# Streaming of the experts' down-projection weights moved from the sync engine's program to the scalar engine's, with the scalar block loop split by expert

A Trainium2 kernel in raw Bass, reviewed for correctness before it was run.

## The reference

~~~python
import jax
import jax.numpy as jnp
from jax import lax
import numpy as np
D_MODEL = 1024
BATCH = 1
SEQ = 256
DEPTH = 1
CHUNK = 64
D_MIX = D_MODEL
D_CONV = D_MIX // 2
D_LRU = D_MIX - D_CONV
CONV_GROUPS = 8
LRU_HEADS = 8
LRU_HEAD_DIM = D_LRU // LRU_HEADS
SHORT_CONV_WIDTH = 3
LRU_CONV_WIDTH = 4
LRU_C = 8.0
IN_COLS = 3 * D_CONV + 2 * D_LRU
N_EXPERTS = 32
TOP_K = 4
D_EXPERT = D_MODEL
SWIGLU_LIMIT = 7.0
SWIGLU_ALPHA = 1.702
EXPERT_BLOCK = 256
LN_EPS = 1e-5
DEEPNORM_ALPHA = (2.0 * DEPTH) ** 0.25
DEEPNORM_BETA = (8.0 * DEPTH) ** -0.25
kernel_name = "hybrid_conv_rglru_moe_deepnorm"
def _layer_norm(x, g, b):
    xf = x.astype(jnp.float32)
    mu = jnp.mean(xf, axis=-1, keepdims=True)
    var = jnp.mean(jnp.square(xf - mu), axis=-1, keepdims=True)
    return ((xf - mu) * lax.rsqrt(var + LN_EPS) * g.astype(jnp.float32) + b.astype(jnp.float32)).astype(x.dtype)
def _causal_depthwise_conv(u, w):
    k = w.shape[0]
    return lax.conv_general_dilated(
        u, w[:, None, :].astype(u.dtype), window_strides=(1,), padding=[(k - 1, 0)],
        dimension_numbers=('NWC', 'WIO', 'NWC'), feature_group_count=u.shape[-1])
def _linear_recurrence_combine(left, right):
    a_l, b_l = left
    a_r, b_r = right
    return a_l * a_r, a_r * b_l + b_r
def _rg_lru(u, w_r, b_r, w_i, b_i, lam):
    bsz, seq, width = u.shape
    uh = u.reshape(bsz, seq, LRU_HEADS, LRU_HEAD_DIM)
    r = jax.nn.sigmoid((jnp.einsum('bshi,hij->bshj', uh, w_r).reshape(bsz, seq, width) + b_r).astype(jnp.float32))
    i = jax.nn.sigmoid((jnp.einsum('bshi,hij->bshj', uh, w_i).reshape(bsz, seq, width) + b_i).astype(jnp.float32))
    log_a = -LRU_C * r * jax.nn.softplus(-lam.astype(jnp.float32))
    a = jnp.exp(log_a)
    b = jnp.sqrt(-jnp.expm1(2.0 * log_a)) * (i * u.astype(jnp.float32))
    _, h = lax.associative_scan(_linear_recurrence_combine, (a, b), axis=1)
    return h.astype(u.dtype)
def _mixer(x, w_in, conv_w, lru_conv_w, lru_conv_b, w_rgate, b_rgate, w_igate, b_igate, lru_lambda, w_out):
    proj = jnp.einsum('bsd,dc->bsc', x, w_in)
    c_b, c_c, c_h, r_x, r_g = jnp.split(
        proj, [D_CONV, 2 * D_CONV, 3 * D_CONV, 3 * D_CONV + D_LRU], axis=-1)
    y_conv = c_b * _causal_depthwise_conv(c_c * c_h, conv_w)
    u = _causal_depthwise_conv(r_x, lru_conv_w) + lru_conv_b
    y_lru = _rg_lru(u, w_rgate, b_rgate, w_igate, b_igate, lru_lambda) * jax.nn.gelu(r_g)
    mix = jnp.concatenate([y_conv, y_lru], axis=-1)
    return jnp.einsum('bsc,cd->bsd', mix, w_out)
def _moe(x, w_router, b_router, w_gu, b_gu, w_dn, b_dn):
    bsz, seq, d = x.shape
    n_tok = bsz * seq
    n_assign = n_tok * TOP_K
    n_blocks = -(-n_assign // EXPERT_BLOCK) + N_EXPERTS
    xt = x.reshape(n_tok, d)
    logits = (xt @ w_router + b_router).astype(jnp.float32)
    top_v, top_e = lax.top_k(logits, TOP_K)
    gates = jax.nn.softmax(top_v, axis=-1).astype(x.dtype)
    flat_e = top_e.reshape(-1)
    order = jnp.argsort(flat_e)
    e_sorted = flat_e[order]
    counts = jnp.bincount(flat_e, length=N_EXPERTS)
    padded = (counts + EXPERT_BLOCK - 1) // EXPERT_BLOCK * EXPERT_BLOCK
    pad_end = jnp.cumsum(padded)
    pad_start = pad_end - padded
    grp_start = jnp.cumsum(counts) - counts
    dest = pad_start[e_sorted] + jnp.arange(n_assign) - grp_start[e_sorted]
    x_pad = jnp.zeros((n_blocks * EXPERT_BLOCK, d), x.dtype).at[dest].set(xt[order // TOP_K])
    block_e = jnp.minimum(
        jnp.searchsorted(pad_end, jnp.arange(n_blocks) * EXPERT_BLOCK, side='right'), N_EXPERTS - 1)
    def expert_block(args):
        xb, e = args
        h = xb @ w_gu[e] + b_gu[e]
        h_glu = jnp.minimum(h[:, :D_EXPERT], SWIGLU_LIMIT)
        h_lin = jnp.clip(h[:, D_EXPERT:], -SWIGLU_LIMIT, SWIGLU_LIMIT)
        act = h_glu * jax.nn.sigmoid(SWIGLU_ALPHA * h_glu) * (h_lin + 1.0)
        return act @ w_dn[e] + b_dn[e]
    y_pad = lax.map(expert_block, (x_pad.reshape(n_blocks, EXPERT_BLOCK, d), block_e))
    y_pad = y_pad.reshape(n_blocks * EXPERT_BLOCK, d)
    slot = jnp.zeros((n_assign,), dest.dtype).at[order].set(dest)
    y = y_pad[slot].reshape(n_tok, TOP_K, d)
    return jnp.einsum('tkd,tk->td', y, gates).reshape(bsz, seq, d)
def setup_inputs(seed: int = 0) -> dict:
    key = jax.random.key(seed)
    ks = jax.random.split(key, 22)
    f32 = jnp.float32
    nrm = lambda k, shape, s: jax.random.normal(k, shape, f32) * s
    u = jax.random.uniform(ks[11], (DEPTH, D_LRU), f32, minval=0.9, maxval=0.999)
    s = u ** (1.0 / LRU_C)
    lru_lambda = jnp.log(s) - jnp.log1p(-s)
    return {
        "x": nrm(ks[0], (BATCH, SEQ, D_MODEL), 1.0),
        "w_in": nrm(ks[1], (DEPTH, D_MODEL, IN_COLS), D_MODEL ** -0.5),
        "conv_w": nrm(ks[2], (DEPTH, SHORT_CONV_WIDTH, D_CONV), SHORT_CONV_WIDTH ** -0.5),
        "lru_conv_w": nrm(ks[3], (DEPTH, LRU_CONV_WIDTH, D_LRU), LRU_CONV_WIDTH ** -0.5),
        "lru_conv_b": nrm(ks[4], (DEPTH, D_LRU), 0.01),
        "w_rgate": nrm(ks[5], (DEPTH, LRU_HEADS, LRU_HEAD_DIM, LRU_HEAD_DIM), LRU_HEAD_DIM ** -0.5),
        "b_rgate": nrm(ks[6], (DEPTH, D_LRU), 0.01),
        "w_igate": nrm(ks[7], (DEPTH, LRU_HEADS, LRU_HEAD_DIM, LRU_HEAD_DIM), LRU_HEAD_DIM ** -0.5),
        "b_igate": nrm(ks[8], (DEPTH, D_LRU), 0.01),
        "lru_lambda": lru_lambda,
        "w_out": nrm(ks[9], (DEPTH, D_MIX, D_MODEL), D_MIX ** -0.5 * DEEPNORM_BETA),
        "ln1_g": 1.0 + nrm(ks[10], (DEPTH, D_MODEL), 0.02),
        "ln1_b": nrm(ks[12], (DEPTH, D_MODEL), 0.02),
        "w_router": nrm(ks[13], (DEPTH, D_MODEL, N_EXPERTS), D_MODEL ** -0.5),
        "b_router": nrm(ks[14], (DEPTH, N_EXPERTS), 0.01),
        "w_gate_up": nrm(ks[15], (DEPTH, N_EXPERTS, D_MODEL, 2 * D_EXPERT), D_MODEL ** -0.5),
        "b_gate_up": nrm(ks[16], (DEPTH, N_EXPERTS, 2 * D_EXPERT), 0.01),
        "w_down": nrm(ks[17], (DEPTH, N_EXPERTS, D_EXPERT, D_MODEL), D_EXPERT ** -0.5 * DEEPNORM_BETA),
        "b_down": nrm(ks[18], (DEPTH, N_EXPERTS, D_MODEL), 0.01),
        "ln2_g": 1.0 + nrm(ks[19], (DEPTH, D_MODEL), 0.02),
        "ln2_b": nrm(ks[20], (DEPTH, D_MODEL), 0.02),
    }
def reference(x, w_in, conv_w, lru_conv_w, lru_conv_b, w_rgate, b_rgate, w_igate, b_igate, lru_lambda,
              w_out, ln1_g, ln1_b, w_router, b_router, w_gate_up, b_gate_up, w_down, b_down, ln2_g, ln2_b):
    for l in range(DEPTH):
        mixed = _mixer(x, w_in[l], conv_w[l], lru_conv_w[l], lru_conv_b[l], w_rgate[l], b_rgate[l],
                       w_igate[l], b_igate[l], lru_lambda[l], w_out[l])
        x = _layer_norm(DEEPNORM_ALPHA * x + mixed, ln1_g[l], ln1_b[l])
        ffn = _moe(x, w_router[l], b_router[l], w_gate_up[l], b_gate_up[l], w_down[l], b_down[l])
        x = _layer_norm(DEEPNORM_ALPHA * x + ffn, ln2_g[l], ln2_b[l])
    return x
_drawn_inputs = setup_inputs
def setup_inputs(seed=0):
    import zlib
    import numpy as np
    out = dict(_drawn_inputs(seed))
    spreads = {}
    factors = {'lru_conv_b': 3.111,
     'b_rgate': 64.0,
     'b_igate': 44.491,
     'b_router': 3.451,
     'b_gate_up': 8.0,
     'b_down': 8.0,
     'ln2_g': 8.054,
     'ln2_b': 8.37}
    for name, (base, spread) in spreads.items():
        noise = np.random.default_rng([zlib.crc32(name.encode()), seed]).standard_normal(out[name].shape)
        drawn = base * np.exp(spread * noise) if base else spread * noise
        out[name] = jnp.asarray(drawn.astype(out[name].dtype))
    for name, factor in factors.items():
        out[name] = (out[name] * factor).astype(out[name].dtype)
    return out
~~~

## The kernel before

This version passed the check below.

Parts that the change does not touch are left out, as marked.

~~~python
from contextlib import ExitStack
import concourse.bass as bass
from concourse import mybir
F32 = mybir.dt.float32
BF16 = mybir.dt.bfloat16
I32 = mybir.dt.int32
U32 = mybir.dt.uint32
ALU = mybir.AluOpType
ACT = mybir.ActivationFunctionType
AX = mybir.AxisListType
P = 128
SLOTS = 32
GROUPS = P // SLOTS
LRU_C = 8.0
SWIGLU_LIMIT = 7.0
SWIGLU_ALPHA = 1.702
LN_EPS = 1e-5
TOP_K = 4
GELU_IN = 2.0 * (2.0 / 3.141592653589793) ** 0.5
GELU_CUBE = 0.044715
TINY = 1e-35
def trunk(nc, x, w_in, conv_w, lru_conv_w, lru_conv_b, w_rgate, b_rgate, w_igate, b_igate, lru_lambda, w_out,
          ln1_g, ln1_b, w_router, b_router, w_gate_up, b_gate_up, w_down, b_down, ln2_g, ln2_b, out):
    SEQ, D = x.shape[1], x.shape[2]
    KT = D // P
    TH = SEQ // P
    C = D // 2
    CT = C // P
    E = w_router.shape[2]
    F = w_down.shape[2]
    HD = w_rgate.shape[2]
    CW = conv_w.shape[1]
    LW = lru_conv_w.shape[1]
    alpha = (2.0 * x.shape[0]) ** 0.25
    assert (SEQ, D, E, F) == (256, 1024, 32, 1024) and 2 * HD == P
    QF = F // GROUPS
    MAXB = TOP_K * SEQ // SLOTS + E
    GC = 4
    DC = 2
    GK = KT // GC
    PIECE = 512
    RX, RG, CC, CH, CB = range(5)
    COLS = {RX: 3 * C, RG: 3 * C + C, CC: C, CH: 2 * C, CB: 0}
    with ExitStack() as ctx:
        def sb(name, shape, dt=F32):
            return ctx.enter_context(nc.sbuf_tensor(name, shape, dt))
        def sem(name):
            return ctx.enter_context(nc.semaphore(name))
        gu_buf = sb("gu_buf", [P, 2, KT, 2 * F])
        dn_buf = sb("dn_buf", [P, DC, GROUPS, D])
        xs = sb("xs", [P, TH, D])
        turned = sb("turned", [P, KT, SEQ])
# ... lines 53 to 59 left out
        ones_bf = sb("ones_bf", [P, P], BF16)
        block_base = sb("block_base", [P, MAXB + 1])
        part_iota = sb("part_iota", [P, 1])
        b_rout = sb("b_rout", [P, E])
# ... lines 64 to 75 left out
        small = sb("small", [P, 384])
        bounds = sb("bounds", [1, E + 1], I32)
        expert_of = sb("expert_of", [1, P], I32)
        w_piece = gu_buf[:, 1].rearrange("p (s a) (b n) -> p s (a b) n", s=4, n=PIECE)
        piece_slot = {RX: 0, RG: 1, CC: 2, CH: 3, CB: 0}
        w_out_v = gu_buf[:, 1, 2:6].rearrange("p a (b n) -> p (a b) n", n=D)
        scratch = dn_buf[:].rearrange("p m j n -> p (m j n)")
        at = [0]
        def take(n):
# ... lines 85 to 97 left out
        mix_v = mix[:].rearrange("p k t -> p (k t)")
        y_sb = mix_v[:, 0:D]
        b_dn = mix_v[0:E, D:2 * D]
        b_gu = turned_v[:, 0:2 * QF]
        gates_t = turned_v[0:E, 2 * QF:2 * QF + SEQ]
        dn_extra = [late[:, 0, :], late[:, 1, :], mix_v[:, D:2 * D], turned_v[:, D:2 * D]]
        ident_v = ident[:].rearrange("p (j e) -> p j e", j=GROUPS)
        sel_bf = bias_sel[:].rearrange("p j s -> p (j s)")[:, 0:E].bitcast(BF16).rearrange("p (h e) -> p h e", h=TH)
        prm = small[:, 0:64]
        N_PRM = CT * (LW + CW + 4)
        off_lw, off_cw, off_lb, off_br, off_bi, off_lam = [CT * v for v in (0, LW, LW + CW, LW + CW + 1, LW + CW + 2, LW + CW + 3)]
        ps = ctx.enter_context(nc.psum_tensor("ps", [P, 8, 512], F32))
        HB, Y0, Y1, TB = 4, 5, 6, 7
        def half(bank, n):
            return ps[:, bank, 256 * n:256 * n + 256]
        S = {n: sem(n) for n in (
            "x_in0", "x_in1", "params_in", "matrices_in", "router_in", "wout_in0", "wout_in1", "ln1_in", "ln2_in", "bgu_in", "bdn_in", "extra_in", "stored",
            "ident_ok", "consts", "params_zero", "matrices_zero", "closed_zero",
            "params_ps", "params_ok", "xt_ps", "xt_act", "xt_dve", "proj", "rx_sb", "rg_sb", "cc_sb", "u_ok", "lam_ok", "lam_sig",
            "softplus_ok", "gates_ps", "gate_sb", "tanh_ok", "tanh_kept", "sqrt_ok", "gelu_in", "gelu_sig", "ch_used",
            "mix_lru", "mix_conv", "lru_out_ps", "out_ps",
            "var_ok", "centred", "rstd_ok", "x1_ok", "x1t_ps", "x1t_act", "x1t_dve", "lpart_ps", "lpart_sb", "logits_ps", "exp_in", "exp_ok",
            "gates_ok", "gates_t_ps", "gates_t_ok", "sel_ok", "rank_ps", "closed_ok", "closed_ps", "bounds_ok",
            "onehot0", "rows0_ps", "rows0_sb", "rows0_t_ps",
            "rows_t_ok", "sel_bias", "h_ps", "onehot_ok", "y0_sb", "y1_sb", "back_sb", "rows_ps", "gated_ok", "back_ps", "act_ok",
            "act_t_ps", "rows_sb", "rows_t_ps", "act_t_sb", "y0_ps", "y_ps", "glu_ok", "lin_ok", "scaled_ok", "sig_ok",
            "acc_done", "fin_var", "fin_centred", "fin_rstd", "fin_ok", "dve_link", "pool_link")}
        w_in_s = [sem(f"w_in{i}") for i in range(5)]
        rx2_in = sem("rx2_in")
        gu_in = [[sem(f"gu_in{b}{c}") for c in range(GC)] for b in range(2)]
        dn_in = [sem(f"dn_in{c}") for c in range(DC)]
        gu_used = [sem(f"gu_used{c}") for c in range(GC - 1)] + [S["h_ps"]]
        dn_used = [sem("dn_used0"), S["y_ps"]]
        gu_src = w_gate_up[0].rearrange("e (k p) n -> e p k n", p=P)
        dn_src = w_down[0].rearrange("e (j m p) n -> e m p j n", p=P, m=DC)
        w_in_src = w_in[0].rearrange("(k p) n -> p k n", p=P)
        w_out_src = w_out[0].rearrange("(k p) n -> p k n", p=P)
        x_src = x[0].rearrange("(h p) d -> p h d", p=P)
        out_dst = out[0].rearrange("(h p) d -> p h d", p=P)
        block = ctx.enter_context(nc.Block())
        @block.sync
        def _(sp):
            def load_gu(e, b, c):
                return sp.dma_start(gu_buf[:, b, GK * c:GK * (c + 1), :], gu_src[e][:, GK * c:GK * (c + 1), :]).then_inc(gu_in[b][c], 16)
            def load_dn(e, c):
                return sp.dma_start(dn_buf[:, c], dn_src[e, c]).then_inc(dn_in[c], 16)
            for h in range(TH):
                sp.dma_start(xs[:, h, :], x_src[:, h, :]).then_inc(S[f"x_in{h}"], 16)
            sp.wait_ge(S["params_zero"], 1)
            row = 0
            for src, n in ((lru_conv_w[0].rearrange("k (i p) -> (k i) p", p=P), LW), (conv_w[0].rearrange("k (i p) -> (k i) p", p=P), CW),
                           (lru_conv_b[0].rearrange("(i p) -> i p", p=P), 1), (b_rgate[0].rearrange("(i p) -> i p", p=P), 1),
                           (b_igate[0].rearrange("(i p) -> i p", p=P), 1), (lru_lambda[0].rearrange("(i p) -> i p", p=P), 1)):
                sp.dma_start(params_in[row:row + n * CT, :], src).then_inc(S["params_in"], 16)
                row += n * CT
            half_p = PIECE // 2
            sp.dma_start(w_piece[:, piece_slot[RX], :, 0:half_p], w_in_src[:, :, COLS[RX]:COLS[RX] + half_p]).then_inc(w_in_s[RX], 16)
            sp.dma_start(w_piece[:, piece_slot[RX], :, half_p:], w_in_src[:, :, COLS[RX] + half_p:COLS[RX] + PIECE]).then_inc(rx2_in, 16)
            for i in (RG, CC, CH):
                sp.dma_start(w_piece[:, piece_slot[i]], w_in_src[:, :, COLS[i]:COLS[i] + PIECE]).then_inc(w_in_s[i], 16)
            sp.wait_ge(S["proj"], 1)
            sp.dma_start(w_piece[:, piece_slot[CB]], w_in_src[:, :, COLS[CB]:COLS[CB] + PIECE]).then_inc(w_in_s[CB], 16)
            for c in range(2):
                load_gu(0, 0, c)
            sp.wait_ge(S["proj"], 2)
            sp.dma_start(w_out_v[:, 0:CT], w_out_src[:, CT:KT]).then_inc(S["wout_in0"], 16)
            for c in range(2, GC):
                load_gu(0, 0, c)
            sp.wait_ge(S["gates_ps"], 2)
            sp.dma_start(late[:, 0, :], ln1_g[0:1, :].to_broadcast([P, D])).then_inc(S["ln1_in"], 16)
            sp.dma_start(late[:, 1, :], ln1_b[0:1, :].to_broadcast([P, D])).then_inc(S["ln1_in"], 16)
            sp.wait_ge(S["proj"], 3)
            sp.dma_start(w_out_v[:, CT:KT], w_out_src[:, 0:CT]).then_inc(S["wout_in1"], 16)
            sp.wait_ge(S["proj"], 4)
            load_gu(1, 1, 3)
            sp.wait_ge(S["proj"], 5)
            load_gu(1, 1, 0)
            bias_src = b_gate_up[0].rearrange("e (two j n) -> j e two n", two=2, j=GROUPS)
            for j in range(GROUPS):
                sp.dma_start(b_gu[E * j:E * (j + 1), :].rearrange("p (two n) -> p two n", two=2), bias_src[j]).then_inc(S["bgu_in"], 16)
            def load_extra(j):
                sp.dma_start(dn_extra[j], dn_src[1, 0][:, j, :]).then_inc(S["extra_in"], 16)
            load_extra(3)
            sp.wait_ge(S["mix_lru"], 1)
            sp.wait_ge(S["mix_conv"], 2)
            for c in range(DC):
                load_dn(0, c)
            sp.wait_ge(S["lru_out_ps"], 1)
            load_gu(1, 1, 1)
            sp.wait_ge(S["out_ps"], 2 * TH)
            load_gu(1, 1, 2)
            sp.wait_ge(S["x1_ok"], 2 * TH)
            load_extra(0)
            load_extra(1)
            sp.wait_ge(S["lpart_ps"], 1)
            load_extra(2)
            sp.wait_ge(S["bounds_ok"], 1)
            def blocks_before(e):
                return sp.value_load(bounds[0:1, bass.ds(e, 1)], min_val=1, max_val=MAXB)
            def stream_gu(e, b):
                used = blocks_before(e - 1)
                for c in range(GC):
                    sp.wait_ge(gu_used[c], used)
                    sp.dma_start(gu_buf[:, b, GK * c:GK * (c + 1), :],
                                 gu_src[bass.ds(e, 1)].rearrange("o p k n -> p (o k) n")[:, GK * c:GK * (c + 1), :]).then_inc(gu_in[b][c], 16)
            def stream_dn_chunk(e, c, used):
                sp.wait_ge(dn_used[c], used)
                sp.dma_start(dn_buf[:, c], dn_src[bass.ds(e, 1), c].rearrange("o p j n -> p (o j) n")).then_inc(dn_in[c], 16)
            def stream_dn(e):
                used = blocks_before(e)
                for c in range(DC):
                    stream_dn_chunk(e, c, used)
            stream_gu(2, 0)
            after_0 = blocks_before(1)
            stream_dn_chunk(1, 1, after_0)
            stream_dn_chunk(2, 0, after_0)
            stream_dn_chunk(2, 1, blocks_before(2))
            sp.dma_start(b_dn, b_down[0]).then_inc(S["bdn_in"], 16)
            stream_gu(3, 1)
            with sp.Fori(2, E // 2) as pair:
                stream_dn(pair * 2 - 1)
                stream_gu(pair * 2, 0)
                stream_dn(pair * 2)
                stream_gu(pair * 2 + 1, 1)
            stream_dn(E - 1)
            sp.dma_start(late[:, 0, :], ln2_g[0:1, :].to_broadcast([P, D])).then_inc(S["ln2_in"], 16)
            sp.dma_start(late[:, 1, :], ln2_b[0:1, :].to_broadcast([P, D])).then_inc(S["ln2_in"], 16)
            for h in range(TH):
                for c in range(2):
                    sp.wait_ge(S["fin_ok"], 2 * h + c + 1)
                    sp.dma_start(out_dst[:, h, 512 * c:512 * c + 512], xs[:, h, 512 * c:512 * c + 512]).then_inc(S["stored"], 16)
            sp.wait_ge(S["stored"], 16 * 2 * TH)
        @block.gpsimd
        def _(pool):
            links = [0]
            def link(ins):
                links[0] += 1
                ins.then_inc(S["pool_link"], 1)
                pool.wait_ge(S["pool_link"], links[0])
            nc.gpsimd.memset(params_in, 0.0).then_inc(S["params_zero"], 1)
            link(nc.gpsimd.memset(ident[:], 0.0))
            nc.gpsimd.affine_select(out=ident[:], in_=ident[:], compare_op=ALU.not_equal, fill=1.0, base=0,
                                    pattern=[[-1, P]], channel_multiplier=1).then_inc(S["ident_ok"], 1)
            nc.gpsimd.memset(late[:, 0, 0:CT * P], 0.0).then_inc(S["matrices_zero"], 1)
            nc.gpsimd.memset(late[:, 1, 0:CT * P], 0.0).then_inc(S["matrices_zero"], 1)
            nc.gpsimd.iota(slot_iota[:], pattern=[[0, GROUPS], [1, SLOTS]], base=0, channel_multiplier=0,
                           allow_small_or_imprecise_dtypes=True)
            nc.gpsimd.iota(block_base[:], pattern=[[SLOTS, MAXB + 1]], base=0, channel_multiplier=0,
                           allow_small_or_imprecise_dtypes=True)
            nc.gpsimd.iota(part_iota[:], pattern=[[0, 1]], base=0, channel_multiplier=1,
                           allow_small_or_imprecise_dtypes=True)
            link(nc.gpsimd.memset(gated[:, 0, :], 1.0))
            link(nc.gpsimd.affine_select(out=gated[:, 1, :], in_=gated[:, 0, :], compare_op=ALU.is_gt, fill=0.0, base=0,
                                         pattern=[[1, P]], channel_multiplier=-1))
            nc.gpsimd.tensor_copy(before[:], gated[:, 1, :])
            nc.gpsimd.tensor_copy(ones_bf[:], gated[:, 0, :])
            pool.wait_ge(S["ident_ok"], 1)
            nc.gpsimd.tensor_scalar(scaled_ident, ident[:], alpha, None, ALU.mult)
            nc.gpsimd.memset(closed, 0.0).then_inc(S["closed_zero"], 1)
            nc.gpsimd.memset(small[:, 380:382], -0.5).then_inc(S["consts"], 1)
            nc.gpsimd.memset(back[:], 0.0).then_inc(S["back_sb"], 1)
            for h in range(TH):
                pool.wait_ge(S["var_ok"], h + 1)
                nc.gpsimd.tensor_tensor(small[:, 374 + h:375 + h], small[:, 370 + h:371 + h], small[:, 380:381], ALU.pow).then_inc(S["rstd_ok"], 1)
            pool.wait_ge(S["lpart_ps"], 1)
            nc.gpsimd.memset(y_sb[:, 0:512], 0.0).then_inc(S["y0_sb"], 1)
            nc.gpsimd.memset(y_sb[:, 512:D], 0.0).then_inc(S["y1_sb"], 1)
            for h in range(TH):
                pool.wait_ge(S["fin_var"], h + 1)
                nc.gpsimd.tensor_tensor(small[:, 374 + h:375 + h], small[:, 370 + h:371 + h], small[:, 380:381], ALU.pow).then_inc(S["fin_rstd"], 1)
        @block.scalar
        def _(act):
            for b in (0, 2):
                act.wait_ge(S["xt_ps"], b + 1)
                nc.scalar.copy(turned[:, 2 * b:2 * b + 2, :], ps[:, b, :].rearrange("p (k t) -> p k t", k=2)).then_inc(S["xt_act"], 1)
            act.wait_ge(S["matrices_zero"], 2)
            for dst, src in ((wr_bd, w_rgate), (wi_bd, w_igate)):
                heads = src[0].rearrange("(i two) r c -> two r i c", two=2)
                for s in range(2):
                    act.dma_start(dst[HD * s:HD * (s + 1), :, HD * s:HD * (s + 1)], heads[s]).then_inc(S["matrices_in"], 16)
            act.dma_start(wr[:], w_router[0].rearrange("(k p) e -> p k e", p=P)).then_inc(S["router_in"], 16)
            act.dma_start(b_rout[:], b_router[0:1, :].to_broadcast([P, E])).then_inc(S["router_in"], 16)
            act.wait_ge(S["lam_ok"], 1)
            nc.scalar.activation(small[:, 80:84], small[:, 76:80], ACT.Sigmoid).then_inc(S["lam_sig"], 1)
            act.wait_ge(S["proj"], 1)
            for b in range(2):
                nc.scalar.copy(rx[:, 2 * b:2 * b + 2, LW - 1:], ps[:, 4 + b, :].rearrange("p (i t) -> p i t", i=2)).then_inc(S["rx_sb"], 1)
            act.wait_ge(S["proj"], 2)
            for b in range(2):
                nc.scalar.copy(gel[:, 2 * b:2 * b + 2, :], ps[:, 6 + b, :].rearrange("p (i t) -> p i t", i=2)).then_inc(S["rg_sb"], 1)
            for n, (dst, off) in enumerate(((rgate, off_br), (igate, off_bi))):
                act.wait_ge(S["gates_ps"], n + 1)
                act.wait_ge(S["params_ok"], 1)
                for i in range(CT):
                    nc.scalar.activation(dst[:, i, :], half(4 + 2 * n + i // 2, i % 2), ACT.Sigmoid,
                                         bias=prm[:, off + i:off + i + 1]).then_inc(S["gate_sb"], 1)
            act.wait_ge(S["softplus_ok"], 1)
            act.wait_ge(S["gate_sb"], CT)
            for i in range(CT):
                nc.scalar.activation(rgate[:, i, :], rgate[:, i, :], ACT.Tanh, scale=small[:, 64 + i:65 + i]).then_inc(S["tanh_ok"], 1)
            act.wait_ge(S["gelu_in"], 1)
            nc.scalar.activation(gel2, gel2, ACT.Sigmoid, scale=GELU_IN).then_inc(S["gelu_sig"], 1)
            act.wait_ge(S["tanh_kept"], 1)
            nc.scalar.activation(rgate, rgate, ACT.Sqrt).then_inc(S["sqrt_ok"], 1)
            act.wait_ge(S["proj"], 3)
            for b in range(2):
                nc.scalar.copy(cv[:, 2 * b:2 * b + 2, CW - 1:], ps[:, b, :].rearrange("p (i t) -> p i t", i=2)).then_inc(S["cc_sb"], 1)
            for n in range(3):
                act.wait_ge(S["x1t_ps"], n + 1)
                nc.scalar.copy(x1t[:, n // 2, CT * (n % 2):CT * (n % 2 + 1), :],
                               ps[:, 4 + n, :].rearrange("p (k t) -> p k t", k=CT)).then_inc(S["x1t_act"], 1)
            act.wait_ge(S["lpart_ps"], 1)
            nc.scalar.copy(glu[:], half(HB, 0)).then_inc(S["lpart_sb"], 1)
            act.wait_ge(S["exp_in"], 1)
            nc.scalar.activation(small[:, 128:192], small[:, 64:128], ACT.Sigmoid).then_inc(S["exp_ok"], 1)
            act.wait_ge(S["rows0_ps"], 1)
            nc.scalar.copy(rows[:], half(Y0, 0)).then_inc(S["rows0_sb"], 1)
            act.wait_ge(S["rows0_t_ps"], 1)
            nc.scalar.copy(rows_t[:], half(Y0, 0).rearrange("p (b s) -> p b s", b=2)).then_inc(S["rows_t_ok"], 1)
            act.wait_ge(S["gates_t_ps"], 1)
            nc.scalar.copy(gates_t, ps[0:E, TB, 0:SEQ]).then_inc(S["gates_t_ok"], 1)
            act.wait_ge(S["bounds_ok"], 1)
            n_blocks = act.value_load(bounds[0:1, E:E + 1], min_val=1, max_val=MAXB)
            with act.Fori(0, n_blocks) as g:
                now = g + 1
                act.wait_ge(S["glu_ok"], now)
                nc.scalar.activation(sig[:], glu[:], ACT.Sigmoid, scale=SWIGLU_ALPHA).then_inc(S["sig_ok"], 1)
                act.wait_ge(S["rows_ps"], now)
                nc.scalar.copy(rows[:], half(Y0, 0)).then_inc(S["rows_sb"], 1)
                act.wait_ge(S["back_ps"], now)
                nc.scalar.copy(back[:], half(Y1, 0)).then_inc(S["back_sb"], 1)
                act.wait_ge(S["rows_t_ps"], now)
                nc.scalar.copy(rows_t[:], half(HB, 0).rearrange("p (b s) -> p b s", b=2)).then_inc(S["rows_t_ok"], 1)
                act.wait_ge(S["y0_ps"], now)
                nc.scalar.copy(y_sb[:, 0:512], ps[:, Y0, :]).then_inc(S["y0_sb"], 1)
        @block.vector
        def _(dve):
            V = nc.vector
            links = [0]
            def link(ins):
                links[0] += 1
                ins.then_inc(S["dve_link"], 1)
                dve.wait_ge(S["dve_link"], links[0])
            V.memset(rx[:, :, 0:LW - 1], 0.0)
            V.memset(cv[:, :, 0:CW - 1], 0.0)
            for b in (1, 3):
                dve.wait_ge(S["xt_ps"], b + 1)
                V.tensor_copy(turned[:, 2 * b:2 * b + 2, :], ps[:, b, :].rearrange("p (k t) -> p k t", k=2)).then_inc(S["xt_dve"], 1)
            dve.wait_ge(S["params_ps"], 1)
            V.tensor_copy(prm, ps[:, TB, 0:64]).then_inc(S["params_ok"], 1)
            dve.wait_ge(S["consts"], 1)
            V.tensor_reduce(stack_ident[:], ident[:].rearrange("p (j e) -> p e j", e=E), AX.X, ALU.add)
            lam = prm[:, off_lam:off_lam + CT]
            t = [small[:, 72 + CT * i:72 + CT * (i + 1)] for i in range(6)]
            dve.wait_ge(S["params_ok"], 1)
            link(V.tensor_scalar(t[0], lam, -1.0, None, ALU.mult))
            link(V.tensor_tensor(t[1], t[0], lam, ALU.min))
            V.tensor_scalar(t[5], t[0], 0.0, None, ALU.max).then_inc(S["lam_ok"], 1)
            dve.wait_ge(S["lam_sig"], 1)
            link(V.tensor_scalar(t[3], t[2], -1.0, 2.0, ALU.mult, ALU.add))
            link(V.reciprocal(t[4], t[3]))
            link(V.tensor_tensor(t[0], t[2], t[4], ALU.mult))
            link(V.tensor_tensor(t[1], t[0], t[0], ALU.mult))
            link(V.memset(t[3], 1.0 / 17))
            for n in range(7, -1, -1):
                link(V.tensor_tensor(t[4], t[3], t[1], ALU.mult))
                link(V.tensor_scalar(t[3], t[4], 1.0 / (2 * n + 1), None, ALU.add))
            link(V.scalar_tensor_tensor(t[2], t[0], 2.0, t[3], ALU.mult, ALU.mult))
            link(V.tensor_tensor(t[4], t[2], t[5], ALU.add))
            V.tensor_scalar(small[:, 64:64 + CT], t[4], LRU_C / 2, None, ALU.mult).then_inc(S["softplus_ok"], 1)
            for b in range(2):
                dve.wait_ge(S["rx_sb"], b + 1)
                for k in range(LW - 1, -1, -1):
                    for i in (2 * b, 2 * b + 1):
                        w = prm[:, off_lw + CT * k + i:off_lw + CT * k + i + 1]
                        if k == LW - 1:
                            ins = V.tensor_scalar(u[:, i, :], rx[:, i, k:k + SEQ], w, prm[:, off_lb + i:off_lb + i + 1], ALU.mult, ALU.add)
                        else:
                            ins = V.scalar_tensor_tensor(u[:, i, :], rx[:, i, k:k + SEQ], w, u[:, i, :], ALU.mult, ALU.add)
                    if k:
                        link(ins)
                ins.then_inc(S["u_ok"], 1)
            dve.wait_ge(S["rg_sb"], 2)
            dve.wait_ge(S["u_ok"], 2)
            link(V.tensor_tensor(gel2, gel, gel, ALU.mult))
            link(V.tensor_scalar(gel2, gel2, GELU_CUBE, 1.0, ALU.mult, ALU.add))
            V.tensor_tensor(gel2, gel2, gel, ALU.mult).then_inc(S["gelu_in"], 1)
            dve.wait_ge(S["tanh_ok"], CT)
            link(V.tensor_scalar(rec, rgate, 1.0, None, ALU.add))
            V.tensor_scalar(rgate, rgate, TINY, None, ALU.max).then_inc(S["tanh_kept"], 1)
            link(V.reciprocal(rec, rec))
            dve.wait_ge(S["gate_sb"], 2 * CT)
            link(V.tensor_tensor(igate, igate, u, ALU.mult))
            dve.wait_ge(S["sqrt_ok"], 1)
            link(V.scalar_tensor_tensor(rgate, rgate, 2.0, rec, ALU.mult, ALU.mult))
            link(V.tensor_tensor(igate, igate, rgate, ALU.mult))
            link(V.tensor_scalar(rec, rec, 2.0, -1.0, ALU.mult, ALU.add))
            for i in range(CT):
                ins = V.tensor_tensor_scan(u[:, i, :], rec[:, i, :], igate[:, i, :], 0.0, ALU.mult, ALU.add)
            link(ins)
            dve.wait_ge(S["gelu_sig"], 1)
            link(V.tensor_tensor(gel, gel, gel2, ALU.mult))
            V.tensor_tensor(mix[:, CT:KT, :], u, gel, ALU.mult).then_inc(S["mix_lru"], 1)
            dve.wait_ge(S["proj"], 4)
            dve.wait_ge(S["cc_sb"], 2)
            for b in range(2):
                V.tensor_tensor(cv[:, 2 * b:2 * b + 2, CW - 1:], cv[:, 2 * b:2 * b + 2, CW - 1:],
                                ps[:, 2 + b, :].rearrange("p (i t) -> p i t", i=2), ALU.mult).then_inc(S["ch_used"], 1)
            dve.wait_ge(S["ch_used"], 2)
            for k in range(CW):
                for i in range(CT):
                    w = prm[:, off_cw + CT * k + i:off_cw + CT * k + i + 1]
                    if k == 0:
                        ins = V.tensor_scalar(mix[:, i, :], cv[:, i, k:k + SEQ], w, None, ALU.mult)
                    else:
                        ins = V.scalar_tensor_tensor(mix[:, i, :], cv[:, i, k:k + SEQ], w, mix[:, i, :], ALU.mult, ALU.add)
                link(ins)
            dve.wait_ge(S["proj"], 5)
            for b in range(2):
                V.tensor_tensor(mix[:, 2 * b:2 * b + 2, :], mix[:, 2 * b:2 * b + 2, :],
                                ps[:, 4 + b, :].rearrange("p (i t) -> p i t", i=2), ALU.mult).then_inc(S["mix_conv"], 1)
            stats = small[:, 336:360].rearrange("p (h c s) -> p h c s", h=TH, c=2)
            mv = small[:, 360:364].rearrange("p (h s) -> p h s", h=TH)
            def norm_stats(h, c):
                return V.bn_stats(stats[:, h, c, :], ps[:, 2 * h + c, :])
            def norm_variance(h, var_sem):
                link(V.bn_aggr(mv[:, h, :], stats[:, h, :, :]))
                V.tensor_scalar(small[:, 370 + h:371 + h], mv[:, h, 1:2], LN_EPS, None, ALU.add).then_inc(var_sem, 1)
            def normalise(chunks, centred_sem, rstd_sem, done_sem):
                for n in range(len(chunks) + 1):
                    if n < len(chunks):
                        h, c = chunks[n]
                        v = ps[:, 2 * h + c, :]
                        V.scalar_tensor_tensor(v, v, mv[:, h, 0:1], late[:, 0, 512 * c:512 * c + 512], ALU.subtract, ALU.mult).then_inc(centred_sem, 1)
                    if n:
                        h, c = chunks[n - 1]
                        dve.wait_ge(centred_sem, 2 * h + c + 1)
                        dve.wait_ge(rstd_sem, h + 1)
                        V.scalar_tensor_tensor(xs[:, h, 512 * c:512 * c + 512], ps[:, 2 * h + c, :], small[:, 374 + h:375 + h],
                                               late[:, 1, 512 * c:512 * c + 512], ALU.mult, ALU.add).then_inc(done_sem, 1)
            dve.wait_ge(S["ln1_in"], 32)
# ... lines 439 to 492 left out
            V.memset(zero, 0.0)
            V.memset(bounds[:, 0:1], 0)
            link(V.tensor_scalar(nb_s, nb_i, SLOTS.bit_length() - 1, None, ALU.logical_shift_right))
            link(V.tensor_copy(nb, nb_s))
            link(V.tensor_tensor_scan(ends, nb, zero, 0.0, ALU.add, ALU.add))
            V.tensor_copy(bounds[0:1, 1:E + 1], ends[0:1, :]).then_inc(S["bounds_ok"], 1)
            link(V.tensor_scalar(small[:, 96:128], ends, part_iota[:], None, ALU.is_le))
            dve.wait_ge(S["closed_zero"], 1)
# ... lines 501 to 517 left out
            dve.wait_ge(S["rows0_ps"], 1)
            n_blocks = dve.value_load(bounds[0:1, E:E + 1], min_val=1, max_val=MAXB)
            with dve.Fori(0, n_blocks) as g:
                now = g + 1
                e = dve.value_load(expert_of[0:1, bass.ds(g, 1)], min_val=0, max_val=E - 1)
                e_next = dve.value_load(expert_of[0:1, bass.ds(now, 1)], min_val=0, max_val=E - 1)
                for h in range(TH):
                    ins = V.tensor_scalar(gated[:, h, :], onehot[:, h].rearrange("p j s -> p (j s)"), gates[:, h, bass.ds(e, 1)], None, ALU.mult)
                ins.then_inc(S["gated_ok"], 1)
                dve.wait_ge(S["gated_ok"], now)
                pick(block_base[:, bass.ds(now, 1)], lambda h: places[:, h, bass.ds(e_next, 1)]).then_inc(S["onehot_ok"], 1)
                dve.wait_ge(S["h_ps"], now)
                V.tensor_scalar(glu[:], half(HB, 0), SWIGLU_LIMIT, None, ALU.min).then_inc(S["glu_ok"], 1)
# ... lines 531 to 535 left out
                V.tensor_tensor(lin[:], lin[:], sig[:], ALU.mult).then_inc(S["act_ok"], 1)
                V.tensor_copy(bias_sel[:], ident_v[:, :, bass.ds(e_next, 1)].to_broadcast([P, GROUPS, SLOTS])).then_inc(S["sel_bias"], 1)
                dve.wait_ge(S["act_t_ps"], now)
                V.tensor_copy(act_t[:], half(TB, 0).rearrange("p (b s) -> p b s", b=2)).then_inc(S["act_t_sb"], 1)
                dve.wait_ge(S["y_ps"], now)
                V.tensor_copy(y_sb[:, 512:D], ps[:, Y1, :]).then_inc(S["y1_sb"], 1)
            dve.wait_ge(S["ln2_in"], 32)
# ... lines 543 to 551 left out
        def _(pe):
            T = nc.tensor
# ... lines 554 to 676 left out
            def turn_gates():
# ... lines 678 to 680 left out
                ins.then_inc(S["gates_t_ps"], 1)
            def expert_block(now, after, b, loads, down, first=False):
                pe.wait_ge(S["rows_t_ok"], now)
                for c in range(GC):
# ... lines 685 to 691 left out
                    if c < GC - 1:
                        ins.then_inc(gu_used[c], 1)
                    if first and c == 1:
                        turn_gates()
                pe.wait_ge(S["sel_bias"], now)
# ... lines 697 to 712 left out
                pe.wait_ge(S["act_t_sb"], now)
                for m in range(DC):
                    landed, count, weights = down[m]
                    pe.wait_ge(landed, count)
                    for c in range(2):
                        if m == 0 and c == 1:
                            pe.wait_ge(S["back_sb"], after)
                        for j in range(GROUPS):
                            ins = T.matmul(ps[SLOTS * j:SLOTS * (j + 1), Y0 + c, :], act_t[:, m, SLOTS * j:SLOTS * (j + 1)],
                                           weights[j][:, 512 * c:512 * c + 512], start=(m == 0), stop=(m == DC - 1))
                        if m == DC - 1 and c == 0:
                            ins.then_inc(S["y0_ps"], 1)
                    if m == 0:
                        ins.then_inc(dn_used[0], 1)
                ins.then_inc(S["y_ps"], 1)
            def down_at(m, count):
                return dn_in[m], count, [dn_buf[:, m, j, :] for j in range(GROUPS)]
            def expert(e, b, loads, down):
                first = pe.value_load(bounds[0:1, bass.ds(e, 1)], min_val=1, max_val=MAXB - 1)
                end = pe.value_load(bounds[0:1, bass.ds(e + 1, 1)], min_val=1, max_val=MAXB)
                with pe.Fori(first, end) as g:
                    expert_block(g + 1, g + 2, b, loads, down)
            down_0 = [down_at(m, 16) for m in range(DC)]
            expert_block(1, 2, 0, 16, down_0, first=True)
            pe.wait_ge(S["bounds_ok"], 1)
            end = pe.value_load(bounds[0:1, 1:2], min_val=1, max_val=MAXB)
            with pe.If(end > 1):
                with pe.Fori(1, end) as g:
                    expert_block(g + 1, g + 2, 0, 16, down_0)
            expert(1, 1, 16, [(S["extra_in"], 16 * GROUPS, dn_extra), down_at(1, 32)])
            def pair_of_experts(pair):
                for b in range(2):
                    e = pair * 2 + b
                    expert(e, b, (pair + 1) * 16, [down_at(0, e * 16), down_at(1, (e + 1) * 16)])
            with pe.Fori(1, E // 2 - 1) as pair:
                pair_of_experts(pair)
            pe.wait_ge(S["bdn_in"], 16)
            pe.wait_ge(S["gates_t_ok"], 1)
            for h in range(TH):
                for c in range(2):
                    T.matmul(ps[:, 2 * h + c, :], gates_t[:, P * h:P * (h + 1)], b_dn[:, 512 * c:512 * c + 512],
                             start=False, stop=False, skip_group_check=True)
            with pe.Fori(E // 2 - 1, E // 2) as pair:
                pair_of_experts(pair)
            n_blocks = pe.value_load(bounds[0:1, E:E + 1], min_val=1, max_val=MAXB)
            pe.wait_ge(S["y0_sb"], n_blocks + 1)
            pe.wait_ge(S["back_sb"], n_blocks + 1)
            for c in range(2):
                if c:
                    pe.wait_ge(S["y1_sb"], n_blocks + 1)
                for ins in combine(c):
                    ins.then_inc(S["acc_done"], 1)
_INS = ["x", "w_in", "conv_w", "lru_conv_w", "lru_conv_b", "w_rgate", "b_rgate", "w_igate", "b_igate", "lru_lambda", "w_out",
        "ln1_g", "ln1_b", "w_router", "b_router", "w_gate_up", "b_gate_up", "w_down", "b_down", "ln2_g", "ln2_b"]
def kernel(**inputs):
    import numpy as _np
    import concourse.bacc as _bacc
    from concourse.bass_utils import run_bass_kernel_spmd as _run
    nc = _bacc.Bacc("TRN2", target_bir_lowering=False, num_devices=1)
    arrays, args = {}, []
    for name in _INS:
        a = _np.ascontiguousarray(inputs[name])
        arrays[f"in_{name}_dram"] = a
        args.append(nc.dram_tensor(f"in_{name}_dram", a.shape, mybir.dt.from_np(a.dtype), kind="ExternalInput").ap())
    shape = _np.shape(inputs["x"])
    args.append(nc.dram_tensor("out_0_dram", shape, F32, kind="ExternalOutput").ap())
# ... lines 779 to 782 left out
~~~

## The change

The sync queue carried both weight streams, so a gate-up load could sit behind a wait for a down-projection buffer, and the reverse. The change leaves the gate-up stream on the sync engine and issues the down-projection loads from the scalar engine. The scalar engine's loop over blocks is split into one loop per expert, so that after an expert's last block it waits for `y_ps` and then fetches the next expert's two chunks into `dn_buf`. Counts on `dn_in` and the tensor engine's program stay as they were.

~~~diff
--- before.py
+++ after.py
@@ -199,28 +199,14 @@
                 for c in range(GC):
                     sp.wait_ge(gu_used[c], used)
                     sp.dma_start(gu_buf[:, b, GK * c:GK * (c + 1), :],
                                  gu_src[bass.ds(e, 1)].rearrange("o p k n -> p (o k) n")[:, GK * c:GK * (c + 1), :]).then_inc(gu_in[b][c], 16)
-            def stream_dn_chunk(e, c, used):
-                sp.wait_ge(dn_used[c], used)
-                sp.dma_start(dn_buf[:, c], dn_src[bass.ds(e, 1), c].rearrange("o p j n -> p (o j) n")).then_inc(dn_in[c], 16)
-            def stream_dn(e):
-                used = blocks_before(e)
-                for c in range(DC):
-                    stream_dn_chunk(e, c, used)
             stream_gu(2, 0)
-            after_0 = blocks_before(1)
-            stream_dn_chunk(1, 1, after_0)
-            stream_dn_chunk(2, 0, after_0)
-            stream_dn_chunk(2, 1, blocks_before(2))
             sp.dma_start(b_dn, b_down[0]).then_inc(S["bdn_in"], 16)
             stream_gu(3, 1)
             with sp.Fori(2, E // 2) as pair:
-                stream_dn(pair * 2 - 1)
                 stream_gu(pair * 2, 0)
-                stream_dn(pair * 2)
                 stream_gu(pair * 2 + 1, 1)
-            stream_dn(E - 1)
             sp.dma_start(late[:, 0, :], ln2_g[0:1, :].to_broadcast([P, D])).then_inc(S["ln2_in"], 16)
             sp.dma_start(late[:, 1, :], ln2_b[0:1, :].to_broadcast([P, D])).then_inc(S["ln2_in"], 16)
             for h in range(TH):
                 for c in range(2):
@@ -316,10 +302,9 @@
             nc.scalar.copy(rows_t[:], half(Y0, 0).rearrange("p (b s) -> p b s", b=2)).then_inc(S["rows_t_ok"], 1)
             act.wait_ge(S["gates_t_ps"], 1)
             nc.scalar.copy(gates_t, ps[0:E, TB, 0:SEQ]).then_inc(S["gates_t_ok"], 1)
             act.wait_ge(S["bounds_ok"], 1)
-            n_blocks = act.value_load(bounds[0:1, E:E + 1], min_val=1, max_val=MAXB)
-            with act.Fori(0, n_blocks) as g:
+            def block_of(g):
                 now = g + 1
                 act.wait_ge(S["glu_ok"], now)
                 nc.scalar.activation(sig[:], glu[:], ACT.Sigmoid, scale=SWIGLU_ALPHA).then_inc(S["sig_ok"], 1)
                 act.wait_ge(S["rows_ps"], now)
@@ -329,8 +314,30 @@
                 act.wait_ge(S["rows_t_ps"], now)
                 nc.scalar.copy(rows_t[:], half(HB, 0).rearrange("p (b s) -> p b s", b=2)).then_inc(S["rows_t_ok"], 1)
                 act.wait_ge(S["y0_ps"], now)
                 nc.scalar.copy(y_sb[:, 0:512], ps[:, Y0, :]).then_inc(S["y0_sb"], 1)
+            def expert_of_act(e):
+                first = act.value_load(bounds[0:1, bass.ds(e, 1)], min_val=1, max_val=MAXB - 1)
+                end = act.value_load(bounds[0:1, bass.ds(e + 1, 1)], min_val=1, max_val=MAXB)
+                with act.Fori(first, end) as g:
+                    block_of(g)
+            def fetch_dn(e, c):
+                act.dma_start(dn_buf[:, c], dn_src[bass.ds(e, 1), c].rearrange("o p j n -> p (o j) n")).then_inc(dn_in[c], 16)
+            end = act.value_load(bounds[0:1, 1:2], min_val=1, max_val=MAXB)
+            with act.Fori(0, end) as g:
+                block_of(g)
+            act.wait_ge(S["y_ps"], end)
+            fetch_dn(1, 1)
+            fetch_dn(2, 0)
+            expert_of_act(1)
+            act.wait_ge(S["y_ps"], act.value_load(bounds[0:1, 2:3], min_val=1, max_val=MAXB))
+            fetch_dn(2, 1)
+            with act.Fori(2, E - 1) as e:
+                expert_of_act(e)
+                act.wait_ge(S["y_ps"], act.value_load(bounds[0:1, bass.ds(e + 1, 1)], min_val=1, max_val=MAXB))
+                for c in range(DC):
+                    fetch_dn(e + 1, c)
+            expert_of_act(E - 1)
         @block.vector
         def _(dve):
             V = nc.vector
             links = [0]
~~~

## The check

The check is the build for the chip, then a run in the instruction-level simulator with its race detector on. The run must end, and the outputs must be finite and agree with the reference within bounds. The ways it can end:

A. it passes
B. a data race: two accesses to the same memory (SBUF, PSUM or DRAM) that nothing orders, a PSUM bank conflict among them
C. a semaphore race: a wait that different increments can meet, or an increment or clear that is not ordered with a wait and can change what the wait sees
D. deadlock or hang: instructions wait on each other for ever, whether the build finds the cycle, the simulator stops, or the run times out
E. NaN or inf turns up in an output or on the way
F. wrong values: finite, but they differ from the reference by more than the check allows
G. a read of memory that was never written or still holds another tile's data, or an access out of bounds
H. the build refuses the kernel: no space, an operand or instruction that the hardware rules do not allow, or a check of the builder such as low-precision accumulation
I. the chip stops the program with an error

## The review, before the run

**`dn_buf` against the tensor engine's reads.** Every new `fetch_dn` is issued after a wait on `y_ps`, at `end` for expert 0 and at `bounds[e + 1]` for later experts. `y_ps` is raised by the last matmul of a block, after both chunks have been read. Matmuls complete in program order, so this wait covers chunk 0 as well as chunk 1. It is stricter than the old `dn_used[0]` wait, and safe.

**Counts on `dn_in`.**
- The sync engine's `load_dn(0, c)` brings both semaphores to 16.
- `fetch_dn(1, 1)` gives `dn_in[1]` = 32 and `fetch_dn(2, 0)` gives `dn_in[0]` = 32. `fetch_dn(2, 1)` gives `dn_in[1]` = 48.
- The loop `act.Fori(2, E - 1)` runs e = 2..30 and fetches 3..31, ending at 496 and 512.
- The tensor engine waits for `e * 16` and `(e + 1) * 16`, which is 496 and 512 at e = 31. These match.
- Each fetch follows a `y_ps` value that the tensor engine reached only after waiting for the previous load. No two loads are therefore in flight on one `dn_in` semaphore.

**Deadlock.** `y_ps` of an expert's last block needs `back_sb` at g + 2 and `act_t_sb`. The scalar engine's part of that is done in the same block, before the new wait. The next expert's `dn_in` is fetched right after the wait. No cycle was found.

**Scalar loop.** The ranges [0, bounds[1]), [bounds[1], bounds[2]) and so on cover the same g, with the same `now`. Nested loops with loaded bounds and dynamic DMA sources already appear on the tensor and sync engines. The scalar queue already issues DMAs.

**Semaphore `dn_used[0]`.** It is still raised but no longer waited on, which is harmless.

**`late` reloaded with `ln2_g` and `ln2_b`.** `late` holds `dn_extra[0]` and `dn_extra[1]`, read by expert 1. The last `stream_gu(31, 1)` waits for `gu_used` at bounds[30]. That is long after expert 1's down projection, so this is still ordered.

**`b_dn`, the place that deserves the least trust.** The two definitions are `b_dn = mix_v[0:E, D:2 * D]` and `dn_extra = [..., mix_v[:, D:2 * D], ...]`. `b_dn` is therefore partitions 0..31 of `dn_extra[2]`, the same 1024 columns. Expert 1 takes its chunk 0 weights from `dn_extra`: `expert(1, 1, 16, [(S["extra_in"], 16 * GROUPS, dn_extra), down_at(1, 32)])`.

Before the change, the sync program ran `stream_dn_chunk(2, 1, blocks_before(2))` directly ahead of the `b_dn` load. That call waits for `y_ps` ≥ bounds[2], so every block of expert 1 had finished reading `dn_extra[2]`. The wait also ordered the `b_dn` load after `load_extra(2)`, through the tensor engine's wait on `extra_in`.

The removed call carried both orderings. Now only `stream_gu(2, 0)` precedes `sp.dma_start(b_dn, b_down[0])`. Its waits are `gu_used[c]` ≥ bounds[1], which say that expert 0's gate-up matmuls are done. Suppose expert 0 has one block. The sync engine then passes at a count of 1, while expert 1 (g = 1) may not have started. Its matmuls with `weights[2]` are unordered with the `b_dn` write.

`load_extra(2)` into the same bytes is also unordered with it, because the sync engine never waits for `extra_in` and none of its remaining waits ahead of the `b_dn` load implies that the tensor engine has. Sharing the sync queue does not help: the Trainium skill, "DMA: Bandwidth & Descriptors", says an earlier DMA's write may still be outstanding when a later one completes, and only the completion semaphore orders them.

The new `y_ps` wait for bounds[2] is on the scalar engine, which signals nothing to the sync engine. The 8 MiB of gate-up loads queued ahead of `b_dn` may delay the write past expert 1's reads, but that is timing and not order. If it landed early, 32 rows of one of expert 1's weight slices would become `b_down`, giving finite wrong values. A detector based on ordering should report it first.

**Numerics, shapes, PSUM.** No arithmetic, operand shape or bank use changes.

Chances: A 4%, B 87%, C 2%, D 1%, E 0.5%, F 3.5%, G 0.5%, H 1%, I 0.5%.

Forecast: B.

## The result

The version failed with a data race.

~~~text
RaceCondition: Single-core race (core 0)
WRITE(mix) without proper synchronization with prior op WRITE(mix) that updates extra_in to 64, but this WRITE only waited on extra_in >= 0. Both are SDMA packets (numbered per (queue, engine) ring, over the whole run, in the order their producers registered them): prior is packets on HWDGE queue of SP (qSPDynamicHW) engines 0,1,2,3,4,5,6,7,8,9,10,11,12,13,14,15 (#35 on engine 0); current is packets on HWDGE queue of SP (qSPDynamicHW) engines 0,1,2,3,4,5,6,7,8,9,10,11,12,13,14,15 (#40 on engine 0): the two DMAs spray these bytes over their engines differently (or the simulator does not know wh [cut]
Prior Instruction I-100 :  SP DMACopy wait:S[lpart_ps]>=1 out=[dt.float32@mix_set+1024:[[2048, 128], [1, 1024]]] in=[dt.float32@in_w_down_dram_set+1572864:[[1024, 128], [1, 1024]]] queue=qSPDynamicHW mode=Copy oob_is_err=True cce_op=AluOpType.bypass single_packet=False ant_dge_precooked=True  update:S[extra_in]+=16
Current Instruction I-119 :  SP DMACopy out=[dt.float32@mix_set+1024:[[2048, 32], [1, 1024]]] in=[dt.float32@in_b_down_dram_set:[[1024, 32], [1, 1024]]] queue=qSPDynamicHW mode=Copy oob_is_err=True cce_op=AluOpType.bypass single_packet=False ant_dge_precooked=True  update:S[bdn_in]+=16
~~~

## The repair

A later version passed the same check. Against the failing version:

~~~diff
--- before.py
+++ after.py
@@ -195,20 +195,21 @@
             def blocks_before(e):
                 return sp.value_load(bounds[0:1, bass.ds(e, 1)], min_val=1, max_val=MAXB)
             def stream_gu(e, b):
                 used = blocks_before(e - 1)
                 for c in range(GC):
                     sp.wait_ge(gu_used[c], used)
                     sp.dma_start(gu_buf[:, b, GK * c:GK * (c + 1), :],
                                  gu_src[bass.ds(e, 1)].rearrange("o p k n -> p (o k) n")[:, GK * c:GK * (c + 1), :]).then_inc(gu_in[b][c], 16)
             stream_gu(2, 0)
+            stream_gu(3, 1)
+            sp.wait_ge(dn_used[0], blocks_before(2))
             sp.dma_start(b_dn, b_down[0]).then_inc(S["bdn_in"], 16)
-            stream_gu(3, 1)
             with sp.Fori(2, E // 2) as pair:
                 stream_gu(pair * 2, 0)
                 stream_gu(pair * 2 + 1, 1)
             sp.dma_start(late[:, 0, :], ln2_g[0:1, :].to_broadcast([P, D])).then_inc(S["ln2_in"], 16)
             sp.dma_start(late[:, 1, :], ln2_b[0:1, :].to_broadcast([P, D])).then_inc(S["ln2_in"], 16)
             for h in range(TH):
                 for c in range(2):
                     sp.wait_ge(S["fin_ok"], 2 * h + c + 1)
                     sp.dma_start(out_dst[:, h, 512 * c:512 * c + 512], xs[:, h, 512 * c:512 * c + 512]).then_inc(S["stored"], 16)
~~~

## Why

**The fault.** Two DMAs on the sync engine's queue write the same bytes of `mix`.

`dn_extra[2]` is `mix_v[:, D:2 * D]`, on all 128 partitions. `b_dn = mix_v[0:E, D:2 * D]` is partitions 0 to 31 of the same columns. The message shows both at `mix_set+1024`, 1024 elements wide, one over 128 partitions and one over 32.

I-100 is `load_extra(2)`. It reads `w_down` at 1048576 (expert 1) + 2 × 262144 (j = 2) = 1572864. The calls run in the order 3, 0, 1, 2, so it is the fourth raise of 16 and brings `extra_in` to 64. I-119 is the load of `b_down` into `b_dn`.

**What ordered them before.** Ahead of the `b_dn` load stood `stream_dn_chunk(2, 1, blocks_before(2))`. It waited for `dn_used[1]`, which is `y_ps`, to reach `bounds[2]`, the number of blocks up to the end of expert 1.

The tensor engine reaches that count only after expert 1's down projection. That projection begins with a wait for `extra_in` ≥ `16 * GROUPS` = 64. So this one wait put `b_dn` after the landing of `load_extra(2)` and after expert 1's reads of it.

**What was left.** The change moved the call's DMA to the scalar engine, and its wait went too. Only the wait for `bounds_ok`, which the vector engine raises before its block loop, and `stream_gu(2, 0)` now stand between the two writes.

`stream_gu(2, 0)` waits for `gu_used[c]` ≥ `blocks_before(1)` = `bounds[1]`, which covers expert 0's gate-up matmuls. Up to there the tensor engine has run with `down_0`, on `dn_in`, and has not waited for `extra_in`. Nothing the sync engine has seen implies any value of that semaphore, hence "only waited on extra_in >= 0". The scalar engine's own wait for `y_ps` at `bounds[2]` does not reach the sync engine.

**The repair.** The curing line is `sp.wait_ge(dn_used[0], blocks_before(2))`, directly before the load. `dn_used[0]` is raised once per block, on the last matmul of m = 0.

For expert 1, m = 0 is the half that uses `dn_extra` and waits for `extra_in`. At `bounds[2]`, `load_extra(2)` has landed and expert 1 has finished with all of `dn_extra`. This orders both the write against the write and the write against the reads, so it cures the fault. It is also weaker than the old wait for `y_ps`, which covered m = 1 as well.

**The moved line.** Putting `stream_gu(3, 1)` ahead of the wait keeps that load from queuing behind it. By the code it would not be enough alone.

Its waits are for gate-up progress, ending with `h_ps` ≥ `bounds[2]`. Within a block, `h_ps` comes before the down projection: the vector engine waits for `h_ps`, the activation follows, and the tensor engine waits for `act_t_sb` before its down matmuls. Expert 1's last block could therefore still read `dn_extra[2]`. The move alone was not run.

**Not settled.** The tool stopped at the write against the write. Whether it would next have reported `b_dn` against expert 1's matmul reads is not run, though the code leaves those unordered too. No output of the failing version is shown, and the message is cut off.

## On a chip

The hazard is real on a chip: the Trainium skill's page "DMA: Bandwidth & Descriptors" says two DMAs on one queue may finish their writes out of order, and that only the completion semaphore orders them. By the code, either expert 1 could multiply with `b_down` rows in place of weights, or weight rows could stand where the bias belongs, giving finite wrong values. The 8 MiB of gate-up loads between the two writes may hide it; no chip run is shown.

## The review in hindsight

The review was right in letter and in cause. The deciding step was to read the two view definitions side by side and conclude that `b_dn` is "partitions 0..31 of `dn_extra[2]`". It then asked what the deleted `stream_dn_chunk(2, 1, blocks_before(2))` had ordered besides its own buffer, and found that it "carried both orderings".

It checked the remaining waits with the case of a single block in expert 0. It also rejected the shared sync queue as an ordering, which is the point the tool's message turns on.

It put expert 1's matmul reads first and the overlap with `load_extra(2)` second, while the tool reported the second. Both come from the same missing wait, so this is not a flaw in the reasoning.

## What to carry to other kernels

When a DMA and its wait move from one engine's program to another's, list every later instruction on the old engine that relied on that wait, including loads into other buffers. Here a wait written for `dn_buf` also guarded `b_dn`, an alias of a staging area in `mix`. Two loads on the sync engine's queue into the same bytes still need waits that imply the first one's completion before the second one's issue; an intervening load with waits of its own helps only if those waits imply that completion.
